# A change to a kernel

A Trainium2 kernel in raw Bass. Each change is traced through the code before it is run; then its result is given, and at the end why.

## The inputs

From the reference program:

~~~python
D_MODEL = 1024
BATCH = 1
SEQ = 1024
DEPTH = 2
CTX_LEN = 256
GRID_W = 64
HGRN_HEADS = 8
HGRN_HEAD_DIM = D_MODEL // HGRN_HEADS
CHUNK = 64
CONV_WIDTH = 3
FFN_HIDDEN = ((8 * D_MODEL + 3 * 256 - 1) // (3 * 256)) * 256
N_HGRN_LAYERS = (DEPTH + 1) // 2
N_CONV_LAYERS = DEPTH // 2
N_MOD = 6
EPS = 1e-6
F_FLOOR = 1e-6
kernel_name = "hybrid_hgrn2_shortconv_dit_trunk"
_drawn_inputs = setup_inputs
def setup_inputs(seed: int = 0) -> dict:
    key = jax.random.key(seed)
    ks = jax.random.split(key, 16)
    d = D_MODEL
    def nrm(k, shape, scale):
        return scale * jax.random.normal(k, shape, jnp.float32)
    return {
        "x": nrm(ks[0], (BATCH, SEQ, d), 1.0),
        "c": nrm(ks[1], (BATCH, d), 1.0),
        "ctx": nrm(ks[2], (BATCH, CTX_LEN, d), 1.0),
        "c_ctx": nrm(ks[3], (d,), 1.0),
        "ada_w": nrm(ks[4], (DEPTH, d, N_MOD * d), 0.5 * d ** -0.5),
        "ada_b": nrm(ks[5], (DEPTH, N_MOD * d), 0.01),
        "norm_w": 1.0 + nrm(ks[6], (DEPTH, 4, d), 0.05),
        "hgrn_w_in": nrm(ks[7], (N_HGRN_LAYERS, d, 5 * d), d ** -0.5),
        "hgrn_w_out": nrm(ks[8], (N_HGRN_LAYERS, d, d), d ** -0.5),
        "hgrn_gnorm": 1.0 + nrm(ks[9], (N_HGRN_LAYERS, HGRN_HEAD_DIM), 0.05),
        "hgrn_lb": 1.0 + nrm(ks[10], (N_HGRN_LAYERS, HGRN_HEADS * HGRN_HEAD_DIM), 0.5),
        "conv_w_in": nrm(ks[11], (N_CONV_LAYERS, d, 3 * d), d ** -0.5),
        "conv_w": nrm(ks[12], (N_CONV_LAYERS, CONV_WIDTH, d), CONV_WIDTH ** -0.5),
        "conv_w_out": nrm(ks[13], (N_CONV_LAYERS, d, d), d ** -0.5),
        "ffn_w_in": nrm(ks[14], (DEPTH, d, 2 * FFN_HIDDEN), d ** -0.5),
        "ffn_w_out": nrm(ks[15], (DEPTH, FFN_HIDDEN, d), FFN_HIDDEN ** -0.5),
    }
def setup_inputs(seed=0):
    import zlib
    import numpy as np
    out = dict(_drawn_inputs(seed))
    spreads = {}
    factors = {'ctx': 37.297, 'c_ctx': 26.881, 'hgrn_gnorm': 8.731}
    for name, (base, spread) in spreads.items():
        noise = np.random.default_rng([zlib.crc32(name.encode()), seed]).standard_normal(out[name].shape)
        drawn = base * np.exp(spread * noise) if base else spread * noise
        out[name] = __import__('jax').numpy.asarray(drawn.astype(out[name].dtype))
    for name, factor in factors.items():
        out[name] = (out[name] * factor).astype(out[name].dtype)
    return out
~~~

## The kernel

This version passes the check below. Parts that the changes do not touch are left out, as marked.

~~~python
from contextlib import ExitStack
import concourse.bass as bass
from concourse import mybir
F32 = mybir.dt.float32
F32R = mybir.dt.float32r
U8 = mybir.dt.uint8
ACT = mybir.ActivationFunctionType
ALU = mybir.AluOpType
P = 128
D = 1024
KB = D // P
SEQ, CTX = 1024, 256
HALF = 512
GRID_W = 64
HEADS = D // P
FFN = 2816
FFN_GROUPS = FFN // (2 * P)
LAT = SEQ // P
# ... lines 19 to 24 left out
FWD, BWD = 0, 1
# ... lines 26 to 29 left out
G_OUT = HEADS
G_CONV = G_OUT + 4
# ... lines 32 to 35 left out
N_HGRN_OUT = N_HEADS + HEADS * HEAD_PANELS
N_FFN0 = N_HGRN_OUT + KB
N_CONV = N_FFN0 + FFN_GROUPS * 6
N_CONV_OUT = N_CONV + KB * 3
N_FFN1 = N_CONV_OUT + KB
N_PANELS = N_FFN1 + FFN_GROUPS * 6
# ... lines 42 to 51 left out
NSQ = 2 * KB
BY_BLOCK = (0, 1, 5)
AFTER_FFN = (3, 7)
# ... lines 55 to 58 left out
def scan_readers(use):
# ... lines 60 to 69 left out
    if use < U_O:
        return [("state_b", STATE_OPS, STATE_AT[use - U_KVB] - 1)]
    if use < U_BC:
        return [("o_gated", 2, use - U_O)]
# ... lines 74 to 79 stand in the diff
    return t[i] if isinstance(i, int) else t[bass.ds(i, 1)].rearrange("o p n -> (o p) n")
def state_chunks(d):
    if d == FWD:
        return list(range(CHUNKS - 1))
    return list(range(CCH - 1, -1, -1)) + list(range(CHUNKS - 1, CCH, -1))
def build_trunk(nc, x, ctx, cond, ada, ada_bias, norm_w, lb_raw, gnorm, conv_w,
                w_hgrn_in, w_hgrn_out, w_conv_in, w_conv_out, w_ffn_in, w_ffn_out, out):
    base = (nc.sbuf_base + 31) // 32 * 32
    def at(name, kib, shape, dt=F32):
        return nc.alloc_sbuf_tensor_at(name, shape, dt, offset=base + int(kib * 1024))
    h_hi = at("h_hi", 0, [P, KB, SEQ], F32R)
    h_lo = at("h_lo", 32, [P, KB, SEQ], F32R)
    ada_first = at("ada_first", 0, [P, ADA_START, D])
    start_acc = at("start_acc", 184, [P, 2, ADA_START // ADA_GROUP, HALF])
    mix = at("mix", 64, [P, KB, SEQ])
    y = at("y", 64, [P, KB, SEQ])
    w_raw = at("w_raw", 96, [P, 2, D])
    w_hi = at("w_hi", 104, [P, 2, D], F32R)
    w_lo = at("w_lo", 112, [P, 2, D], F32R)
    ada_raw = at("ada_raw", 120, [P, 2, D])
# ... lines 100 to 103 left out
    scaled = at("scaled", 184, [P, 4, HALF])
    modulated = at("modulated", 192, [P, 4, HALF])
    squares = at("squares", 204, [P, 4, HALF])
    hidden_hi = [at(f"hidden_hi{i}", 160 + 16 * i, [P, 2, SEQ], F32R) for i in range(2)]
    hidden_lo = [at(f"hidden_lo{i}", 168 + 16 * i, [P, 2, SEQ], F32R) for i in range(2)]
    gate_act = at("gate_act", 192, [P, 2, HALF])
# ... lines 110 to 138 left out
    def small(name, n):
        t = at(name, small_at[0], [P, n])
        small_at[0] += (4 * n + 31) // 32 * 32 / 1024
        return t
    ones = small("ones", 1)
    zero = small("zero", 1)
    cond_in = small("cond_in", 2 * KB)
    silu_cond = small("silu_cond", 2 * KB)
    bias = small("bias", 12 * KB)
    mods = small("mods", 12 * KB)
    cmods = small("cmods", 2 * KB)
    nw = small("nw", 8 * KB)
    lbr = small("lbr", KB)
    lb_exp = small("lb_exp", 3 * KB)
    lb = small("lb", KB)
    one_minus_lb = small("one_minus_lb", KB)
    gn = small("gn", 1)
    cw = small("cw", 3 * KB)
    in_scale = small("in_scale", 5 * KB)
    out_scale = small("out_scale", 4 * KB)
    var = small("var", KB)
    inv_var = small("inv_var", KB)
    rstd = small("rstd", KB)
# ... lines 162 to 167 stand in the diff
    ctx_mgr = ExitStack()
    with ctx_mgr:
        psum = ctx_mgr.enter_context(nc.psum_tensor("psum", [P, 8 * HALF], F32))
        names = """panel_loaded0 panel_loaded1 w_hi_done panel_split panel_started
            gemm_full gemm_evac ctx_full ctx_evac
# ... lines 173 to 179 stand in the diff
            gate_sig gs_ready o_squared o_gated o_sum_full ovar_done orstd_ready mix_ready mods_ready
            mix_hi mix_split
            hidden_done hidden_hi_done hidden_ready partial_full partial_evac y_zeroed
            conv_done""".split()
        S = {n: ctx_mgr.enter_context(nc.semaphore(n)) for n in names}
# ... lines 185 to 189 left out
        def bank(i, a=0, b=HALF):
            return psum[:, i * HALF + a:i * HALF + b]
# ... lines 192 to 194 left out
        sum_out = [bank(0 if norm in AFTER_FFN else 6, 0, KB) for norm in range(8)]
# ... lines 196 to 199 left out
        def chunk(t, c):
            return t[:, c * P:(c + 1) * P]
        def cols_of(half):
            return slice(half * HALF, (half + 1) * HALF)
# ... lines 204 to 207 left out
        def both(t, first, b):
            one = t[:, 0, first:first + P]
            width = t.shape[2]
            pattern = [list(one.ap[0]), [2 * b, P // (2 * b)], [width + b, 2], [1, b]]
            return bass.AP(tensor=one.tensor, offset=one.offset, ap=pattern)
        Q_HALF, K_HALF = (1, 0), (0, 1)
        def total_of(d, i):
            n = ALL >> i
# ... lines 216 to 221 stand in the diff
            def small_load(dst, src):
                sp.dma_start(dst, src).then_inc(S["small_loaded"], 16)
            def panel(n, slot, src):
                if not (isinstance(n, int) and n < 2):
                    sp.wait_ge(S["panel_split"], n - 1)
                sp.dma_start(w_raw[:, slot, :], src).then_inc(S[f"panel_loaded{slot}"], 16)
            def ada_panel(m, slot):
                if not (isinstance(m, int) and m < 2):
                    sp.wait_ge(S["ada_step"], m * 2 - 2)
                sp.dma_start(ada_raw[:, slot, :], pick(ada, m + ADA_START)).then_inc(S[f"ada_loaded{slot}"], 16)
# ... lines 232 to 250 left out
            with sp.Fori(0, HEADS // 2 - 1) as i:
# ... lines 252 to 287 left out
            with sp.Fori(0, KB // 2) as i:
                for e in range(2):
                    blk = i * 2 + e
                    for j in range(3):
                        panel(blk * 3 + (N_CONV + j), (e + j) % 2, pick(w_conv_in, blk * 3 + j))
                        for a in CONV_ADA[j]:
                            ada_panel(blk * ADA_GROUP + (ADA_GROUP * G_CONV + a), a % 2)
            stream(N_CONV_OUT, KB, w_conv_out)
            ffn_loads(N_FFN1, w_ffn_in[1], w_ffn_out[1])
            for half in range(2):
                for m in range(KB):
                    sp.wait_ge(S["x_updated"], updated(3, m, half))
# ... lines 300 to 302 left out
        def _(pool):
            pool.memset(ones[:, :], 1.0).then_inc(S["consts"], 1)
            pool.memset(zero[:, :], 0.0).then_inc(S["consts"], 1)
# ... lines 306 to 310 left out
            for n, (i, d) in enumerate((i, d) for i in range(LEVELS) for d in (FWD, BWD)):
# ... lines 312 to 314 left out
                                   pattern=[[-2 * b, P // (2 * b)], [0, b]], channel_multiplier=1
                                   ).then_inc(S["masks_f32"], 1)
                pool.wait_ge(S["masks_f32"], 2 * n + 1)
                pool.affine_select(out=m, in_=m, compare_op=ALU.is_ge, fill=0.0,
# ... lines 319 to 333 stand in the diff
                a, b = kb * P, (kb + 1) * P
                pe.matmul(out_ap, w_hi[:, slot, a:b], rhs_hi, start=first, stop=False)
                pe.matmul(out_ap, w_hi[:, slot, a:b], rhs_lo, start=False, stop=False)
                return pe.matmul(out_ap, w_lo[:, slot, a:b], rhs_hi, start=False, stop=last)
            def panel_begin(n):
                pe.wait_ge(S["panel_split"], n + 1)
            def gemm_blocks(n, o, slot, pair, operand_wait=None):
                for half in range(2):
                    dst = bank(2 * pair + half)
                    cols = slice(half * HALF, (half + 1) * HALF)
# ... lines 344 to 346 left out
                    for kb in range(KB):
                        if operand_wait is not None:
                            operand_wait(half, kb)
                        if half == 0 and kb == 0:
                            pe.matmul(dst, w_hi[:, slot, 0:P], h_hi[:, 0, cols], start=True,
                                      stop=False).then_inc(S["panel_started"], 1)
                            pe.matmul(dst, w_hi[:, slot, 0:P], h_lo[:, 0, cols], start=False, stop=False)
                            mm = pe.matmul(dst, w_lo[:, slot, 0:P], h_hi[:, 0, cols], start=False, stop=False)
                        else:
                            mm = products(dst, slot, kb, h_hi[:, kb, cols], h_lo[:, kb, cols],
# ... lines 357 to 360 left out
            def gemm_panel(n, o, slot, pair, operand_wait=None):
                for _ in gemm_blocks(n, o, slot, pair, operand_wait):
                    pass
            def pair_by_halves(n, o, operand_wait):
                for half in range(2):
                    for slot in range(2):
                        dst = bank(2 * half + slot)
                        if half == 0:
                            panel_begin(n + slot)
                        pe.wait_ge(S["gemm_evac"], o + 2 * half + slot + 1)
                        for kb in range(KB):
                            operand_wait(half, slot, kb)
                            rhs_hi, rhs_lo = h_hi[:, kb, cols_of(half)], h_lo[:, kb, cols_of(half)]
                            if kb == 0 and slot == half:
                                pe.matmul(dst, w_hi[:, slot, 0:P], rhs_hi, start=True,
                                          stop=False).then_inc(S["panel_started"], 1)
                                pe.matmul(dst, w_hi[:, slot, 0:P], rhs_lo, start=False, stop=False)
                                mm = pe.matmul(dst, w_lo[:, slot, 0:P], rhs_hi, start=False, stop=False)
# ... lines 379 to 395 stand in the diff
                for c in range(4 * half, 4 * half + 4):
                    mm = pe.matmul(bank(b, (c % 4) * P, (c % 4 + 1) * P), rstd[:, c:c + 1].broadcast_to([P, P]), ident[:, :],
                                   start=True, stop=True)
                mm.then_inc(S["bc_full"], 1)
            def ada_sums(g):
# ... lines 401 to 403 left out
                for j in range(ADA_GROUP):
                    mm = pe.matmul(ada_out[:, j:j + 1], ada_acc[:, j * P:(j + 1) * P], ones[:, :],
                                   start=True, stop=True)
                mm.then_inc(S["ada_summed"], 1)
            pe.sem_inc(S["scan_full"], SCAN_USES)
            pe.sem_inc(S["panel_started"], 1)
# ... lines 410 to 416 stand in the diff
                    for c in range(CCH):
                        mm = pe.matmul(csum_out[:, c:c + 1],
                                       chunk(squares[:, 2 * part + j // 2, :], (j % 2) * CCH + c), ones[:, :],
                                       start=(part == 0 and j == 0 and c == 0), stop=(part == 1 and j == 3),
                                       skip_group_check=True)
# ... lines 422 to 425 left out
            for c in range(CCH):
                mm = pe.matmul(bank(7, c * P, (c + 1) * P), crstd[:, c:c + 1].broadcast_to([P, P]),
                               ident[:, :], start=True, stop=True)
            mm.then_inc(S["cbc_full"], 1)
            for g in range(ADA_START // ADA_GROUP):
                for cond_of in range(2):
                    pe.wait_ge(S["start_step"], 16 * g + 15 + cond_of)
                    for j in range(ADA_GROUP):
                        c = 2 * (ADA_GROUP * g + j) + cond_of
                        mm = pe.matmul(ada_first_out[:, c:c + 1], start_acc[:, cond_of, g, j * P:(j + 1) * P],
                                       ones[:, :], start=True, stop=True)
            mm.then_inc(S["ada_first_done"], 1)
            pe.wait_ge(S["cscaled"], 1)
            def scan_use(hh, use):
                earlier = [u for u in range(use) if u % 2 == use % 2]
                if earlier:
                    for name, per_head, idx in scan_readers(earlier[-1]):
                        pe.wait_ge(S[name], hh * per_head + (credit[name] + idx + 1))
                else:
                    before = [u for u in range(SCAN_USES) if u % 2 == use % 2][-1]
                    for name, per_head, idx in scan_readers(before):
                        pe.wait_ge(S[name], hh * per_head + (credit[name] - per_head + idx + 1))
# ... lines 448 to 508 left out
            def head(gemm_of, parity, scan_of, first=False):
# ... lines 510 to 516 left out
                def steps():
# ... lines 518 to 520 left out
                    for i in range(HEAD_PANELS):
                        wait = (lambda half, kb: pe.wait_ge(S["h_ready"], KB * half + kb + 1)) if first and i == 0 else None
# ... lines 523 to 570 left out
            head(0, 0, None, first=True)
            with pe.Fori(0, HEADS // 2 - 1) as i:
                head(i * 2 + 1, 1, i * 2)
                head(i * 2 + 2, 0, i * 2 + 1)
            head(HEADS - 1, 1, HEADS - 2)
            head(None, 0, HEADS - 1)
# ... lines 577 to 624 stand in the diff
                        broadcast_rstd(norm, 1)
                return wait
            def ffn(f, n0, o0, wait, norm):
                def hidden_panels(n, o, first=0):
                    for j in range(first, FFN_HIDDEN_PANELS):
                        gemm_panel(n + j, o + 2 * j, j % 2, j % 2)
                def out_panels(n, grp, buf):
                    pe.wait_ge(S["hidden_ready"], grp * 4 + (4 * FFN_GROUPS * f + 4))
                    for j in range(FFN_OUT_PANELS):
                        panel_begin(n + j)
                        for m in range(4):
                            for half in range(2):
                                idx = j * 8 + m * 2 + half
                                cols = slice(half * HALF, (half + 1) * HALF)
                                dst = bank(4 + idx % 4)
                                pe.wait_ge(S["partial_evac"], grp * 16 + (16 * FFN_GROUPS * f + idx + 1))
                                for kb in range(2):
                                    a = (kb * 4 + m) * P
                                    mm = pe.matmul(dst, w_hi[:, j, a:a + P], hidden_hi[buf][:, kb, cols],
                                                   start=(kb == 0), stop=False)
                                    if m == 0 and half == 0 and kb == 0:
                                        mm.then_inc(S["panel_started"], 1)
                                    pe.matmul(dst, w_hi[:, j, a:a + P], hidden_lo[buf][:, kb, cols],
                                              start=False, stop=False)
                                    mm = pe.matmul(dst, w_lo[:, j, a:a + P], hidden_hi[buf][:, kb, cols],
                                                   start=False, stop=(kb == 1))
                                mm.then_inc(S["partial_full"], 1)
                def last_out_panels(n, grp, buf):
                    base_f = 16 * FFN_GROUPS * f + 16 * grp
                    pe.wait_ge(S["hidden_ready"], grp * 4 + (4 * FFN_GROUPS * f + 4))
                    for half in range(2):
                        cols = cols_of(half)
                        for j in range(FFN_OUT_PANELS):
                            if half == 0:
                                panel_begin(n + j)
                            for m in range(4):
                                idx = half * 8 + j * 4 + m
                                dst = bank(4 + idx % 4)
                                pe.wait_ge(S["partial_evac"], base_f + idx + 1)
                                for kb in range(2):
                                    a = (kb * 4 + m) * P
                                    mm = pe.matmul(dst, w_hi[:, j, a:a + P], hidden_hi[buf][:, kb, cols],
                                                   start=(kb == 0), stop=False)
                                    if m == 0 and half == j and kb == 0:
                                        mm.then_inc(S["panel_started"], 1)
                                    pe.matmul(dst, w_hi[:, j, a:a + P], hidden_lo[buf][:, kb, cols],
                                              start=False, stop=False)
# ... lines 672 to 683 stand in the diff
                with pe.Fori(0, (FFN_GROUPS - 1) // 2) as i:
                    for e in range(2):
                        hidden_panels(i * 12 + (n0 + 4 + 6 * e), i * 16 + (o0 + 8 + 8 * e))
                        out_panels(i * 12 + (n0 + 8 + 6 * e), i * 2 + e, e)
                last_out_panels(n0 + 6 * FFN_GROUPS - 2, FFN_GROUPS - 1, 0)
            out_projection(N_HGRN_OUT, O_HGRN_OUT, 1, 0, G_OUT)
            next_norm(2)
            ffn(0, N_FFN0, O_FFN0, start_wait(2, NSQ), 3)
            next_norm(4)
            def conv_block(blk, e, first=0):
                for j in range(first, 3):
                    gemm_panel(blk * 3 + (N_CONV + j), blk * 6 + (O_CONV + 2 * j), (e + j) % 2, (e + j) % 2)
                ada_sums(blk + G_CONV)
            pair_by_halves(N_CONV, O_CONV, start_wait(4, 2 * NSQ))
            conv_block(0, 0, 2)
            conv_block(1, 1)
            with pe.Fori(1, KB // 2) as i:
                conv_block(i * 2, 0)
                conv_block(i * 2 + 1, 1)
            out_projection(N_CONV_OUT, O_CONV_OUT, 5, NSQ)
            next_norm(6)
            ffn(1, N_FFN1, O_FFN1, start_wait(6, 3 * NSQ), 7)
        @block.scalar
        def _(act):
# ... lines 708 to 711 left out
            def square_step(norm, j, t):
                m, half = place(norm, j)
                if NSQ * norm + j >= 4:
                    act.wait_ge(S["squares_used"], NSQ * norm + j - 3)
                copy(squares[:, j % 4, :], t[:, m, cols_of(half)], "squares_ready", ACT.Square)
            def root(norm, half):
                c = slice(4 * half, 4 * half + 4)
                act.wait_ge(S["var_done"], 4 * norm + 2 * half + 2)
# ... lines 720 to 739 left out
            for part in range(2):
                act.wait_ge(S["squares_used"], NSQ - 2 + 2 * part)
# ... lines 742 to 747 left out
            def residual_square(norm, sub, j):
                m, half = place(norm, j)
                act.wait_ge(S["x_updated"], updated(sub, m, half))
# ... lines 751 to 756 left out
            def modulate(norm, inst, scale, shift):
                for half in range(2):
                    for m in range(KB):
                        n = NSQ * inst + KB * half + m
                        act.wait_ge(S["scaled_done"], n + 1)
# ... lines 762 to 881 left out
            act.wait_ge(S["scaled_done"], NSQ)
# ... lines 883 to 912 left out
            def ffn(f, o0, norm):
# ... lines 914 to 921 left out
                act.wait_ge(S["h_ready"], NSQ * (2 + 2 * f))
# ... lines 923 to 960 left out
            split_mix(NSQ, lambda m, half: act.wait_ge(S["conv_done"], 5 + 5 * m + 5), O_CONV_OUT)
# ... lines 962 to 967 left out
        def _(dve):
            V = nc.vector
            def tt(dst, a, b, op, sem):
                V.tensor_tensor(dst, a, b, op).then_inc(S[sem], 1)
# ... lines 972 to 981 left out
            tt(e, lbr[:, :], one_layer, ALU.subtract, "params")
            dve.wait_ge(S["masks_f32"], 4 * LEVELS)
            V.tensor_copy(masks[:, :, :], mask_f32[:, :, :]).then_inc(S["gates_done"], 1)
            dve.wait_ge(S["params"], 3)
            V.reciprocal(inv, e).then_inc(S["params"], 1)
# ... lines 987 to 989 left out
            tt(lb[:, :], e, e, ALU.subtract, "params")
            dve.wait_ge(S["params"], 6)
            V.tensor_scalar(one_minus_lb[:, :], lb[:, :], -1.0, 1.0, ALU.mult, ALU.add).then_inc(S["params"], 1)
            dve.wait_ge(S["params"], 7)
# ... lines 994 to 1001 stand in the diff
                V.reciprocal(inv_var[:, c], var[:, c]).then_inc(S["var_done"], 1)
            def make_h(norm, inst):
                def low(half, m):
                    dve.wait_ge(S["h_hi_done"], NSQ * inst + KB * half + m + 1)
                    tt(h_lo[:, m, cols_of(half)], modulated[:, m % 4, :], h_hi[:, m, cols_of(half)],
                       ALU.subtract, "h_ready")
                for half in range(2):
                    dve.wait_ge(S["bc_full"], 2 * norm + half + 1)
                    for m in range(KB):
                        n = NSQ * inst + KB * half + m
                        if n >= 4:
                            dve.wait_ge(S["modulated_done"], n - 3)
                        tt(scaled[:, m % 4, :], xt[:, m, cols_of(half)], bank(bc(norm, half)), ALU.mult, "scaled_done")
                        if m >= 2:
                            low(half, m - 2)
                    low(half, KB - 2)
                    low(half, KB - 1)
                    if norm > 0 and half == 0:
# ... lines 1020 to 1025 stand in the diff
                    for m in range(KB + 1):
                        if m < KB:
                            tt(y[:, m, cols], y[:, m, cols], bank(bc(norm, half)), ALU.mult, "x_updated")
                        if m == 0:
                            continue
                        r = m - 1
                        dve.wait_ge(S["x_updated"], n0 + (2 * r + 1 if r == 0 else 2 * r))
                        V.scalar_tensor_tensor(xt[:, r, cols], y[:, r, cols],
                                               out_scale[:, sub * KB + r:sub * KB + r + 1],
                                               xt[:, r, cols], ALU.mult, ALU.add).then_inc(S["x_updated"], 1)
# ... lines 1036 to 1040 left out
            for g_first in range(ADA_START // ADA_GROUP):
                dve.wait_ge(S[f"ada_first{g_first}"], 16)
                for kb in range(KB):
                    src = ada_first[:, ADA_GROUP * g_first + kb // 2, (kb % 2) * HALF:(kb % 2 + 1) * HALF]
                    for cond_of in range(2):
                        acc = start_acc[:, cond_of, g_first, :]
                        weight = silu_cond[:, 2 * kb + cond_of:2 * kb + cond_of + 1]
                        if kb == 0:
                            V.tensor_scalar(acc, src, weight, None, ALU.mult).then_inc(S["start_step"], 1)
                        else:
                            dve.wait_ge(S["start_step"], 16 * g_first + 2 * kb + cond_of - 1)
                            V.scalar_tensor_tensor(acc, src, weight, acc, ALU.mult, ALU.add
# ... lines 1053 to 1057 left out
            V.tensor_scalar(cvar[:, 0:CCH], csum_out, 1.0 / D, EPS, ALU.mult, ALU.add).then_inc(S["cvar_done"], 1)
            dve.wait_ge(S["cvar_done"], 1)
            V.reciprocal(cvar[:, CCH:2 * CCH], cvar[:, 0:CCH]).then_inc(S["cvar_done"], 1)
# ... lines 1061 to 1068 left out
            def weigh(dst, scale, weights, sem):
                V.scalar_tensor_tensor(dst, scale, 1.0, weights, ALU.add, ALU.mult).then_inc(S[sem], 1)
# ... lines 1071 to 1075 left out
            def ada_rows(g, a):
                dve.wait_ge(S[f"ada_loaded{a % 2}"], g * 32 + 16 * (a // 2 + 1))
                for t in range(2):
# ... lines 1079 to 1081 left out
                    if kb == 0:
                        dve.wait_ge(S["ada_summed"], g + 1)
                        V.tensor_scalar(ada_acc[:, :], src, weight, None, ALU.mult).then_inc(S["ada_step"], 1)
                    else:
                        dve.wait_ge(S["ada_step"], g * 8 + kb)
                        V.scalar_tensor_tensor(ada_acc[:, :], src, weight, ada_acc[:, :],
                                               ALU.mult, ALU.add).then_inc(S["ada_step"], 1)
# ... lines 1089 to 1092 left out
            def head(gemm_of, scan_of):
# ... lines 1094 to 1097 left out
                def q_and_totals(d):
                    V.tensor_tensor(qd[d][:, :], q[:, :], lat(gates[d]), ALU.mult).then_inc(scan_sem[d], 1)
                def decay_level(i):
                    b = 1 << i
                    tot = [total_of(d, i).rearrange("p (n two) -> p n two", two=2) for d in (FWD, BWD)]
                    for part in range(2):
# ... lines 1104 to 1106 left out
                        for d in (FWD, BWD):
                            if part == 0:
                                dve.wait_ge(scan_sem[d], hs * SCAN_STEPS + (1 + 5 * i))
                            n0, n1 = k0 // (2 * b), k1 // (2 * b)
                            kk = halves(k[d][:, k0:k1], b)[:, :, K_HALF[d], :]
                            V.tensor_tensor(kk, kk, tot[d][:, n0:n1, 1 - K_HALF[d]:2 - K_HALF[d]].broadcast_to(
                                [P, n1 - n0, b]), ALU.mult).then_inc(scan_sem[d], 1)
                            if d == BWD:
                                dve.wait_ge(S["scores_evac"], hs * SCORE_EVACS + (SCORE_EVACS + 2 * i + part + 1))
                            n0, n1 = (CTX + q0) // (2 * b), (CTX + q1) // (2 * b)
                            qq = halves(qd[d][:, q0:q1], b)[:, :, Q_HALF[d], :]
                            V.tensor_tensor(qq, qq, tot[d][:, n0:n1, 1 - Q_HALF[d]:2 - Q_HALF[d]].broadcast_to(
                                [P, n1 - n0, b]), ALU.mult).then_inc(scan_sem[d], 1)
# ... lines 1120 to 1126 left out
                def states(d, part):
                    order = state_chunks(d)
                    for j in range(4 * part, min(4 * part + 4, CHUNKS - 1)):
# ... lines 1130 to 1132 left out
                        step = -1 if d == BWD else 1
                        first = 0 if d == FWD else LAT - 1
                        def place(s):
                            return state[d][:, first + step * (1 if s == 1 else s - 2), :]
                        if j == 0:
                            dve.wait_ge(scan_sem[d], hs * SCAN_STEPS + SCAN_STEPS)
                            V.tensor_copy(place(1), src).then_inc(state_sem[d], 1)
                        else:
                            dve.wait_ge(state_sem[d], hs * STATE_OPS + (STATE_OPS + j))
                            c = order[j]
                            V.scalar_tensor_tensor(place(j + 1), place(j), total_of(d, LEVELS)[:, c:c + 1], src,
                                                   ALU.mult, ALU.add).then_inc(state_sem[d], 1)
                if hs is not None:
                    lbs, oml = lb[:, bass.ds(hs, 1)], one_minus_lb[:, bass.ds(hs, 1)]
                    base_g = hs * 6 + 1
                    for d in (FWD, BWD):
# ... lines 1149 to 1152 left out
                        V.tensor_scalar(k[d][:, :], k[d][:, :], oml, None, ALU.mult).then_inc(S["gates_done"], 1)
# ... lines 1154 to 1188 left out
                    V.reciprocal(ovar[:, LAT:2 * LAT], ovar[:, 0:LAT]).then_inc(S["ovar_done"], 1)
# ... lines 1190 to 1210 left out
            def split_mix(inst):
                for half in range(2):
                    for m in range(KB):
                        dve.wait_ge(S["mix_hi"], NSQ * inst + KB * half + m + 1)
                        tt(h_lo[:, m, cols_of(half)], mix[:, m, cols_of(half)], h_hi[:, m, cols_of(half)],
                           ALU.subtract, "mix_split")
            def ffn(f):
                V.memset(y[:, :, :], 0.0).then_inc(S["y_zeroed"], 1)
# ... lines 1219 to 1230 left out
                def add_last_partials(norm):
                    g0 = 16 * FFN_GROUPS * f + 16 * (FFN_GROUPS - 1)
                    dve.wait_ge(S["partial_evac"], g0 + 4)
                    for idx in range(NSQ):
                        m, half = idx % KB, idx // KB
                        dve.wait_ge(S["partial_full"], g0 + idx + 1)
                        tt(y[:, m, cols_of(half)], y[:, m, cols_of(half)], bank(4 + idx % 4), ALU.add,
                           "partial_evac")
                        if idx == KB + 3:
                            variance(norm, 0)
                def add_partials(grp):
                    g0 = 16 * FFN_GROUPS * f
                    dve.wait_ge(S["partial_evac"], grp * 16 + (g0 + 4))
                    for m in range(KB):
                        for half in range(2):
                            idx = 2 * m + half
                            dst = y[:, m, half * HALF:(half + 1) * HALF]
                            dve.wait_ge(S["partial_full"], grp * 16 + (g0 + idx + 1))
                            tt(dst, dst, bank(4 + idx % 4), ALU.add, "partial_evac")
                def hidden_group(grp, o, buf, first=False):
                    for kb in range(2):
                        hidden_block(grp * 2 + kb, o + 4 * kb, buf, kb, first and kb == 0)
                o0 = (O_FFN0, O_FFN1)[f]
                hidden_group(0, o0, 0, first=True)
                dve.wait_ge(S["y_zeroed"], f + 1)
                with dve.Fori(0, (FFN_GROUPS - 1) // 2) as i:
                    for e in range(2):
                        hidden_group(i * 2 + (e + 1), i * 16 + (o0 + 8 + 8 * e), 1 - e)
                        add_partials(i * 2 + e)
                add_last_partials(AFTER_FFN[f])
            split_mix(0)
# ... lines 1262 to 1268 stand in the diff
            dve.wait_ge(S["x_reloaded"], 16)
            dve.wait_ge(S["mods_ready"], 4)
            add_residual(1, 0)
            make_h(2, 1)
# ... lines 1273 to 1275 left out
            def conv_block(blk):
# ... lines 1277 to 1282 left out
                for a in range(ADA_GROUP):
                    ada_rows(blk + G_CONV, a)
# ... lines 1285 to 1288 left out
                V.tensor_scalar(conv_v[:, :], conv_u[:, :], tap(1), None, ALU.mult).then_inc(S["conv_done"], 1)
                dve.wait_ge(S["conv_done"], c0 + 2)
                V.scalar_tensor_tensor(v[:, :, 1:], u[:, :, :GRID_W - 1], tap(0), v[:, :, 1:],
                                       ALU.mult, ALU.add).then_inc(S["conv_done"], 1)
                dve.wait_ge(S["conv_done"], c0 + 3)
                V.scalar_tensor_tensor(v[:, :, :GRID_W - 1], u[:, :, 1:], tap(2), v[:, :, :GRID_W - 1],
                                       ALU.mult, ALU.add).then_inc(S["conv_done"], 1)
# ... lines 1296 to 1298 left out
                ada_bias_add(blk + G_CONV)
            with dve.Fori(0, KB) as i:
                conv_block(i)
            dve.wait_ge(S["ada_evac"], G_CONV + KB)
            tt(out_scale[:, 2 * KB:3 * KB], mods[:, 8 * KB:9 * KB], nw[:, 5 * KB:6 * KB], ALU.mult, "mods_ready")
# ... lines 1304 to 1309 stand in the diff
            make_h(6, 3)
            ffn(1)
            add_residual(7, 3)
def kernel(x, c, ctx, c_ctx, ada_w, ada_b, norm_w, hgrn_w_in, hgrn_w_out, hgrn_gnorm, hgrn_lb,
# ... lines 1314 to 1319 left out
        kb, m = w.shape[0] // P, w.shape[1] // parts // P
# ... lines 1321 to 1327 left out
    arrays["ada"] = np.concatenate([w.reshape(ADA_GROUP, 2, P, -1, HALF).transpose(3, 0, 2, 1, 4).reshape(-1, P, D)
# ... lines 1329 to 1334 left out
    arrays["w_hgrn_in"] = panels(a(hgrn_w_in)[0], 5)[:, list(HEAD_PARTS)].reshape(-1, P, D)
    arrays["w_hgrn_out"] = panels(a(hgrn_w_out)[0]).reshape(-1, P, D)
    arrays["w_conv_in"] = panels(a(conv_w_in)[0], 3)[:, [1, 2, 0]].reshape(-1, P, D)
    arrays["w_conv_out"] = panels(a(conv_w_out)[0]).reshape(-1, P, D)
    arrays["w_ffn_in"] = np.stack([panels(w, 2).reshape(-1, P, D) for w in a(ffn_w_in)])
# ... lines 1340 to 1349 left out
~~~

## The check

Each version is built for the chip and then run in the instruction-level simulator with its race detector on. The run must end, and the outputs must be finite and agree with the reference within bounds. A version can fail by a data race, a semaphore race, a deadlock, NaN or inf, wrong values, a read of memory that it has not written, or a refusal by the build. The simulator fills memory that was never written with NaN and refuses most reads of bytes that still belong to an earlier tile. The race detector takes semaphore waits and drains, with what follows from them, as order. Queue order serves between TensorE's matmuls and transposes, except in the row-tile case below; on another engine it does not order a compute instruction's write after an earlier compute instruction's read, whatever the distance. It also counts as data races, when nothing orders them, two engines on one PSUM bank and 32-partition quadrant, reads included; two matmuls from different row tiles of one tiling mode into one bank and quadrant; and two Pool instructions in which different Q7 cores both read or both write the same 16 partitions, the cores being counted from each operand's start partition. A wait on an engine's compute instruction covers its earlier compute instructions. Most reads of SBUF or PSUM bytes last written under another tensor's name are refused, padding included.

## Change 1, to the kernel above

~~~diff
--- before.py
+++ after.py
@@ -74,6 +74,8 @@
     return [("mix_ready", 2, use - U_BC)]
 def updated(sub, m, half):
     return 2 * KB * (2 * sub + half) + min(2 * m + 3, 2 * KB)
+def added(norm, half):
+    return NSQ * norm + (NSQ - 1 + half if norm in BY_BLOCK else KB * (half + 1))
 def place(norm, j):
     return (j // 2, j % 2) if norm in BY_BLOCK else (j % KB, j // KB)
 def pick(t, i):
@@ -162,6 +164,7 @@
     cvar = small("cvar", 2 * CCH)
     crstd = small("crstd", CCH)
     ada_acc = small("ada_acc", HALF)
+    square_acc = [at("square_acc0", 212, [P, HALF]), small("square_acc1", HALF)]
     ovar = small("ovar", 2 * LAT)
     orstd = small("orstd", LAT)
     assert base + (small_at[0]) * 1024 <= nc.sbuf_usable_end
@@ -173,7 +176,7 @@
             ada_first0 ada_first1 ada_first2 ada_first3 start_step ada_loaded0 ada_loaded1 ada_step ada_first_done ada_summed ada_evac
             small_loaded x_loaded ctx_loaded x_reloaded stored
             masks_f32 consts silu_done cmod_done params
-            squares_ready squares_used var_done rstd_ready bc_full scaled_done x_updated
+            squares_ready squares_used summed var_done rstd_ready bc_full scaled_done x_updated
             modulated_done h_hi_done h_ready
             csq_ready csq_used cvar_done crstd_ready cbc_full cscaled cmodulated chi_done hc_ready
             sigmoids gates_done diag_ready scan_f scan_b k_merged scan_full scan_evac scores_evac state_f state_b
@@ -216,6 +219,18 @@
             if i == 0:
                 return gates[d][:, :]
             return (totals[d] if i % 2 else totals_even[d])[:, 0:n]
+        def add_squares(ops, engine, norm, j):
+            m, half = place(norm, j)
+            acc = square_acc[half][:, :]
+            n = NSQ * norm + j
+            if m == 0:
+                engine.wait_ge(S["squares_ready"], n + 1)
+                ops.tensor_tensor(acc, squares[:, j % 4, :], zero[:, 0:1].broadcast_to([P, HALF]), ALU.add
+                                  ).then_inc(S["squares_used"], 1)
+            else:
+                engine.wait_ge(S["squares_ready"], n + 1)
+                engine.wait_ge(S["squares_used"], n)
+                ops.tensor_tensor(acc, acc, squares[:, j % 4, :], ALU.add).then_inc(S["squares_used"], 1)
         block = ctx_mgr.enter_context(nc.Block())
         @block.sync
         def _(sp):
@@ -319,15 +334,33 @@
                                    base=b * K_HALF[d] + b - 1,
                                    pattern=[[2 * b, P // (2 * b)], [0, b]], channel_multiplier=-1
                                    ).then_inc(S["masks_f32"], 1)
-            with pool.Fori(0, N_PANELS // 2) as i:
-                for slot in range(2):
-                    pool.wait_ge(S[f"panel_loaded{slot}"], i * 16 + 16)
-                    pool.wait_ge(S["panel_started"], i * 2 + slot + 1)
-                    pool.tensor_tensor(w_hi[:, slot, :], w_raw[:, slot, :],
-                                       zero[:, 0:1].broadcast_to([P, D]), ALU.add).then_inc(S["w_hi_done"], 1)
-                    pool.wait_ge(S["w_hi_done"], i * 2 + slot + 1)
-                    pool.tensor_tensor(w_lo[:, slot, :], w_raw[:, slot, :], w_hi[:, slot, :],
-                                       ALU.subtract).then_inc(S["panel_split"], 1)
+            def split(n, slot):
+                pool.wait_ge(S[f"panel_loaded{slot}"], (n - slot) * 8 + 16)
+                pool.wait_ge(S["panel_started"], n + 1)
+                pool.tensor_tensor(w_hi[:, slot, :], w_raw[:, slot, :],
+                                   zero[:, 0:1].broadcast_to([P, D]), ALU.add).then_inc(S["w_hi_done"], 1)
+                pool.wait_ge(S["w_hi_done"], n + 1)
+                pool.tensor_tensor(w_lo[:, slot, :], w_raw[:, slot, :], w_hi[:, slot, :],
+                                   ALU.subtract).then_inc(S["panel_split"], 1)
+            def splits(n0, n1):
+                with pool.Fori(n0 // 2, n1 // 2) as i:
+                    for slot in range(2):
+                        split(i * 2 + slot, slot)
+            def norms_before(n, norms):
+                split(n, 0)
+                for norm in norms:
+                    for j in range(NSQ):
+                        add_squares(pool, pool, norm, j)
+                split(n + 1, 1)
+            splits(0, N_FFN0)
+            norms_before(N_FFN0, (2,))
+            splits(N_FFN0 + 2, N_CONV)
+            norms_before(N_CONV, (3, 4))
+            splits(N_CONV + 2, N_FFN1)
+            norms_before(N_FFN1, (6,))
+            splits(N_FFN1 + 2, N_PANELS)
+            for j in range(NSQ):
+                add_squares(pool, pool, 7, j)
         @block.tensor
         def _(pe):
             def products(out_ap, slot, kb, rhs_hi, rhs_lo, first, last):
@@ -379,17 +412,22 @@
                             else:
                                 mm = products(dst, slot, kb, rhs_hi, rhs_lo, kb == 0, kb == KB - 1)
                         mm.then_inc(S["gemm_full"], 1)
-            def square_sums(norm, j):
-                m, half = place(norm, j)
-                if j == (NSQ - 1 if norm in BY_BLOCK[1:] else KB) and norm > 0:
+            def start_sums(j):
+                m, half = place(0, j)
+                pe.wait_ge(S["squares_ready"], j + 1)
+                for c in range(4):
+                    mm = pe.matmul(sum_out[0][:, 4 * half + c:4 * half + c + 1],
+                                   chunk(squares[:, j % 4, :], c), ones[:, :],
+                                   start=(j == 0 and c == 0), stop=(m == KB - 1), skip_group_check=True)
+                mm.then_inc(S["squares_used"], 1)
+            def norm_sums(norm, half):
+                pe.wait_ge(S["squares_used"], added(norm, half))
+                if half == 1:
                     pe.wait_ge(S["var_done"], 4 * norm + 1)
-                pe.wait_ge(S["squares_ready"], NSQ * norm + j + 1)
-                first = j == 0 or (j == KB and norm not in BY_BLOCK)
                 for c in range(4):
                     mm = pe.matmul(sum_out[norm][:, 4 * half + c:4 * half + c + 1],
-                                   chunk(squares[:, j % 4, :], c), ones[:, :],
-                                   start=(first and c == 0), stop=(m == KB - 1), skip_group_check=True)
-                mm.then_inc(S["squares_used"], 1)
+                                   chunk(square_acc[half], c), ones[:, :], start=True, stop=True)
+                mm.then_inc(S["summed"], 1)
             def broadcast_rstd(norm, half):
                 pe.wait_ge(S["rstd_ready"], 2 * norm + half + 1)
                 b = bc(norm, half)
@@ -410,7 +448,7 @@
             pe.sem_inc(S["ada_summed"], 1)
             pe.wait_ge(S["consts"], 5)
             for j in range(NSQ):
-                square_sums(0, j)
+                start_sums(j)
             for part in range(2):
                 pe.wait_ge(S["csq_ready"], part + 1)
                 for j in range(4):
@@ -577,48 +615,31 @@
             def out_projection(n0, o0, norm, split_before, group=None):
                 pair_by_halves(n0, o0, lambda half, slot, kb: pe.wait_ge(
                     S["mix_split"], split_before + KB * half + kb + 1))
-                square_sums(norm, 0)
-                square_sums(norm, 1)
                 if group is not None:
                     ada_sums(group)
                 with pe.Fori(1, KB // 2 - 1) as i:
                     gemm_panel(i * 2 + n0, i * 4 + o0, 0, 0)
-                    sums_in_loop(norm, i * 4 - 2, 2)
                     gemm_panel(i * 2 + (n0 + 1), i * 4 + (o0 + 2), 1, 1)
-                    sums_in_loop(norm, i * 4, 0)
                     if group is not None:
                         ada_sums(i + group)
                 n, o = n0 + KB - 2, o0 + 2 * KB - 4
                 gemm_panel(n, o, 0, 0)
-                square_sums(norm, NSQ - 6)
-                square_sums(norm, NSQ - 5)
                 if group is not None:
                     ada_sums(group + 3)
                 for step, _ in enumerate(gemm_blocks(n + 1, o + 2, 1, 1)):
-                    if step in (3, 4):
-                        square_sums(norm, NSQ - 7 + step)
                     if step == KB + 3:
-                        square_sums(norm, NSQ - 2)
+                        norm_sums(norm, 0)
                     if step == KB + 6:
                         broadcast_rstd(norm, 0)
-                square_sums(norm, NSQ - 1)
+                norm_sums(norm, 1)
                 broadcast_rstd(norm, 1)
-            def sums_in_loop(norm, j, slot):
-                for half in range(2):
-                    pe.wait_ge(S["squares_ready"], j + (NSQ * norm + half + 1))
-                    for c in range(4):
-                        mm = pe.matmul(sum_out[norm][:, 4 * half + c:4 * half + c + 1],
-                                       chunk(squares[:, slot + half, :], c), ones[:, :],
-                                       start=False, stop=False, skip_group_check=True)
-                    mm.then_inc(S["squares_used"], 1)
             def next_norm(norm):
-                for j in range(KB):
-                    square_sums(norm, j)
+                norm_sums(norm, 0)
                 broadcast_rstd(norm, 0)
             def start_wait(norm, before):
                 def wait(half, slot, kb):
-                    if half == 0 and slot == 0:
-                        square_sums(norm, KB + kb)
+                    if half == 0 and slot == 0 and kb == 4:
+                        norm_sums(norm, 1)
                     if slot == 0:
                         pe.wait_ge(S["h_ready"], before + KB * half + kb + 1)
                     if half == 0 and slot == 1 and kb == 3:
@@ -672,12 +693,10 @@
                                     mm = pe.matmul(dst, w_lo[:, j, a:a + P], hidden_hi[buf][:, kb, cols],
                                                    start=False, stop=(kb == 1))
                                 mm.then_inc(S["partial_full"], 1)
-                                if half == 1 and j == 0:
-                                    square_sums(norm, 2 * m)
-                                    square_sums(norm, 2 * m + 1)
+                                if idx == KB + 3:
+                                    norm_sums(norm, 0)
                     broadcast_rstd(norm, 0)
-                    for j in range(KB, NSQ):
-                        square_sums(norm, j)
+                    norm_sums(norm, 1)
                     broadcast_rstd(norm, 1)
                 pair_by_halves(n0, o0, wait)
                 hidden_panels(n0, o0, 2)
@@ -994,8 +1013,10 @@
             dve.wait_ge(S["gates_done"], 1)
             def variance(norm, half):
                 c = slice(4 * half, 4 * half + 4)
-                last = NSQ - 1 + half if norm in BY_BLOCK else KB * (half + 1)
-                dve.wait_ge(S["squares_used"], NSQ * norm + (last if norm > 0 else NSQ))
+                if norm == 0:
+                    dve.wait_ge(S["squares_used"], NSQ)
+                else:
+                    dve.wait_ge(S["summed"], 2 * (norm - 1) + half + 1)
                 V.tensor_scalar(var[:, c], sum_out[norm][:, c], 1.0 / D, EPS, ALU.mult, ALU.add
                                 ).then_inc(S["var_done"], 1)
                 dve.wait_ge(S["var_done"], 4 * norm + 2 * half + 1)
@@ -1020,6 +1041,8 @@
                         variance(norm, 1)
             def add_residual(norm, sub):
                 for half in range(2):
+                    if norm in BY_BLOCK and half == 0:
+                        add_squares(V, dve, norm, NSQ - 1)
                     dve.wait_ge(S["bc_full"], 2 * norm + half + 1)
                     n0 = 2 * KB * (2 * sub + half)
                     cols = cols_of(half)
@@ -1262,7 +1285,12 @@
             for group in range(G_OUT, G_CONV):
                 for a in range(ADA_GROUP):
                     ada_rows(group, a)
+                if group < G_CONV - 1:
+                    for j in range(4 * (group - G_OUT), 4 * (group - G_OUT) + 4):
+                        add_squares(V, dve, 1, j)
                 ada_bias_add(group)
+            for j in range(NSQ - 4, NSQ - 1):
+                add_squares(V, dve, 1, j)
             dve.wait_ge(S["ada_evac"], G_CONV)
             weigh(in_scale[:, 2 * KB:3 * KB], mods[:, 7 * KB:8 * KB], nw[:, 4 * KB:5 * KB], "mods_ready")
             variance(1, 0)
@@ -1304,6 +1332,8 @@
             weigh(in_scale[:, 3 * KB:4 * KB], mods[:, 10 * KB:11 * KB], nw[:, 6 * KB:7 * KB], "mods_ready")
             tt(out_scale[:, 3 * KB:4 * KB], mods[:, 11 * KB:12 * KB], nw[:, 7 * KB:8 * KB], ALU.mult, "mods_ready")
             split_mix(1)
+            for j in range(NSQ - 1):
+                add_squares(V, dve, 5, j)
             variance(5, 0)
             dve.wait_ge(S["mods_ready"], 7)
             add_residual(5, 2)
~~~

### Trace

1. Hunks in order.
- `added(norm, half)`: the `squares_used` count at which a half's squares are all added.
- `square_acc`: two [P, 512] F32 buffers, one at 212 KiB and one in the small area.
- New semaphore `summed`.
- `add_squares`: folds `squares[:, j % 4, :]` into `square_acc[half]` on Pool or DVE and increments `squares_used`.
- Pool: the panel loop becomes `split`, `splits` and `norms_before`, with norms 2, 3, 4, 6 and 7 added between panels.
- PE: `square_sums` becomes `start_sums` (norm 0) and `norm_sums` (the rest, incrementing `summed`), called from `out_projection`, `next_norm`, `start_wait` and `last_out_panels`.
- DVE: `variance` waits on `summed`; norms 1 and 5 are added on DVE.

2. Space. `squares` at 204 KiB is 4 x 512 x 4 = 8192 bytes, so it ends at 212 KiB, where `square_acc0` (2048 bytes) begins. The start of the small area and other tensors near 212 KiB are left out, so neither the total nor an overlap can be formed. Nothing printed overlaps.

3. Operand legality. Is the Pool add legal? It reads and writes SBUF only, and its `zero[:, 0:1].broadcast_to` form is that of the panel split. `norm_sums` takes `chunk(square_acc[half], c)` as an F32 stationary operand with `ones` moving, output one PSUM column. Each accumulator is first written by the `m == 0` branch, so no unwritten byte enters. Closed.

4. Do four matmuls with `start=True` in one bank destroy one another? The Trainium skill's PSUM page states that such a matmul clears `has_written` bits over the bank, not data. Each column is written once and never accumulated, so columns 0 to 3 keep their sums. Half 1 waits `var_done` at `4 * norm + 1`, after DVE has read half 0 of that bank. Closed.

5. Accumulator reuse. For norm 2, j = 0 writes `square_acc[0]` after `squares_ready` 33. That square follows `x_updated`, written by `add_residual(1, 0)` after `bc_full`, which PE raises after norm 1's sums. The read by PE therefore precedes the rewrite. Within a norm, j with m > 0 waits `squares_used` n, so the previous add to the same half is complete. Closed.

6. Norm 1 on DVE. PE waits `added(1, 0)` = 16 + 15 = 31. DVE adds j = 0..3, 4..7, 8..11 in groups 8, 9 and 10, then 12..14: 16 + 15 = 31. It adds j = 15 in `add_residual` before waiting `bc_full` 3, which PE gives at step KB + 6 after half 0. Could the group order block? `ada_bias_add(8)` needs `ada_sums(8)`, which PE issues after `pair_by_halves`; that pair supplies squares 0..3, which DVE adds earlier. Then panels 2 and 3 supply 4..7 before `ada_sums(9)`. Consistent. Norm 5 has the same counts, with all 15 adds after `split_mix(1)`.

7. Norm 2 on Pool. `norms_before(N_FFN0, (2,))` performs `split(N_FFN0, 0)`, the 16 adds, then `split(N_FFN0 + 1, 1)`. The first split waits `panel_started` N_FFN0 + 1. With the initial `pe.sem_inc(S["panel_started"], 1)`, this needs panels 0..N_FFN0 - 1 started. The last one is started at block half 0, kb 0 of `gemm_blocks(n + 1, ...)`, before `norm_sums(1, 0)`. PE then reaches `next_norm(2)`, whose wait `added(2, 0)` = 40 Pool can meet. Panel N_FFN0 + 1 is needed only at slot 1, after the kb == 4 wait for `added(2, 1)` = 48. No cycle here.

8. Norm 3 on Pool, the same trace with the FFN's last panels. `N_CONV = N_FFN0 + 66`, and `last_out_panels(n0 + 6 * FFN_GROUPS - 2, ...)` uses panels N_CONV - 2 (j = 0) and N_CONV - 1 (j = 1). Its order is half outer, then j, then m, with `idx = half * 8 + j * 4 + m`. The start increment is guarded by `if m == 0 and half == j and kb == 0`. Panel N_CONV - 2 increments at idx 0. Panel N_CONV - 1 increments at half 1, j = 1, m = 0, which is idx 12.

9. The new wait stands at `if idx == KB + 3: norm_sums(norm, 0)`, that is idx 11: half 1, j = 0, m = 3. It executes `pe.wait_ge(S["squares_used"], added(3, 0))` = 48 + 8 = 56 before idx 12 is issued. Who supplies increments 49 to 56? Only the Pool adds of norm 3, in `norms_before(N_CONV, (3, 4))`.

10. That function begins with `split(n, 0)`, n = N_CONV, whose second wait is `pool.wait_ge(S["panel_started"], n + 1)`, that is N_CONV + 1. Count the increments available when PE stands at idx 11: the initial 1, plus one for each of panels 0..N_CONV - 2, which is N_CONV - 1. The total is N_CONV, one short. Is any panel counted twice? `gemm_blocks` increments at half 0, kb 0; `pair_by_halves` once for each slot at `slot == half`; `out_panels` once for each j at m 0, half 0, kb 0. Each panel gives one, so the printed paths give no spare credit. Left-out lines would have to hold an extra increment, but one would break the slot protection that the wait gives.

11. The cycle is thus: PE at idx 11 waits for Pool's adds; Pool waits in `split(N_CONV, 0)` for PE's idx 12 matmul. Could another engine free it? DVE's `variance(3, 0)` at `idx == KB + 3` waits `summed`, which PE gives only after the blocked wait. ACT can square the first four tiles of half 0, but its fifth waits `squares_used` 49, which Pool never gives. Both queues run their waits in program order, so no schedule avoids this.

12. Norm 7 for comparison. Pool's last split, panel N_PANELS - 1, needs `panel_started` N_PANELS, that is panels up to N_PANELS - 2 started. The last of these starts at idx 0. The adds of norm 7 follow with no further split, so idx 11 of the second FFN would not block. Norm 4 is after the norm 3 stall. Norm 6 resembles norm 2: panel N_FFN1 - 1 is started before the sums of norm 5. Only norm 3 is caught, because a next panel's split is placed ahead of its adds.

13. Weighing. The layout near 212 KiB cannot be checked from the printed lines and remains a small doubt; the semaphore counts elsewhere agree. The stall at the end of the first FFN is certain: PE needs `squares_used` 56 at idx 11 while Pool needs the `panel_started` increment of idx 12 first. The forecast is a deadlock.

Verdict before the run: it deadlocks (chance of passing: 4 in 100).

### Result

The version deadlocked.

~~~text
DeadlockException: Deadlock detected!
simulate(): machine quiescent with 56 timeline(s) still parked — deadlock:
  core 0 I-1077: parked on SemWait { wait: SyncWait { sync_type: semaphore, id: 104, ant_name: Some("panel_started"), wait_mode: sem_ge_imm, wait_value: Some(115), wait_reg: None }, receive_overhead_ns: 35 }
  core 0 I-12113: parked on SemWait { wait: SyncWait { sync_type: semaphore, id: 132, ant_name: Some("summed"), wait_mode: sem_ge_imm, wait_value: Some(5), wait_reg: None }, receive_overhead_ns: 7 }
[cut]
~~~

## Trying a fix

Steps 8 to 11 found this fault. I-1077 is Pool in `split(N_CONV, 0)`, wanting `panel_started` 115 = `N_CONV + 1`. I-12113 is DVE in `variance(3, 0)`, wanting `summed` 5. A repair must place norm 3's adds ahead of that split. The rest is cut.

~~~diff
--- before.py
+++ after.py
@@ -356,5 +356,7 @@
             norms_before(N_FFN0, (2,))
             splits(N_FFN0 + 2, N_CONV)
-            norms_before(N_CONV, (3, 4))
+            for j in range(NSQ):
+                add_squares(pool, pool, 3, j)
+            norms_before(N_CONV, (4,))
             splits(N_CONV + 2, N_FFN1)
             norms_before(N_FFN1, (6,))
~~~

Pool's last split before the adds is panel `N_CONV - 1`, which needs only the start at idx 0. The adds then reach 56 for idx 11 and 64 for half 1, while idx 12 supplies 115 for the later split. Norm 4 keeps the place that norm 2 has, and norm 7 already has this order. No count or space total changes. The remaining risk is a fault in norms 4 to 7 or an overlap of `square_acc0` hidden by the stall; it seems modest. Chance of passing: 84 in 100.

The patched version passed the check.

The run confirms that norm 3's adds, placed ahead of `split(N_CONV, 0)`, cure the stall and that norms 4 to 7 complete; the patched version was not run on a chip. All of the change is kept. The patch gives up one freedom: the split of panel N_CONV now also follows norm 3's half 1 adds. By the code, a place for that split after the first eight adds would also serve. The sentence that a repair must place norm 3's adds ahead of the split is too strict: by the printed code, calling `norm_sums(norm, 0)` at idx 12, after the `panel_started` increment, would break the cycle as well. Neither was run.

## Why change 1 failed

The rule comes from the code: each queue meets its waits in program order, so two queues deadlock when each waits for an increment that the other issues later. The original kernel was protected because PE summed ACT's squares itself and Pool only split panels. A chip would hang as well (not run); the Trainium skill's page on debugging hangs lists unsatisfiable semaphore waits as a cause.

The trace in hindsight. Steps 9 and 10 decided it, and their cause is the real one. Step 11 foresaw the DVE wait on `summed` that the message prints.

Step 1 is false in "norms 2, 3, 4, 6 and 7 added between panels": norm 7 comes after `splits(N_FFN1 + 2, N_PANELS)`, with no panel following, as step 12 says. Its words "`variance` waits on `summed`" are false for norm 0, which waits on `squares_used`.

Step 12 names the right norm, but its reason, that a next panel's split is placed ahead of the adds, is not enough. Norms 2, 4 and 6 have such a split too. Norm 3 differs because the credit for that split comes from a matmul that PE issues after its wait for the adds.

Step 2 left the layout near 212 KiB open because of left-out lines. The patched version keeps both `square_acc` buffers, so the check finds no fault there. It also keeps the orders for norms 2, 4, 6 and 7, which supports step 12's finding that norm 3 alone was caught.

To carry over. When work that another engine waits for is placed on a queue behind a wait for that engine's own increments, as here behind a panel split on Pool, count the increments already issued at the exact instruction where the other engine will stand. Take special care where a loop issues them in a different order.
